# A change to a kernel

A Trainium2 kernel in raw Bass. Each change is traced through the code before it is run; then its result is given, and at the end why.

## The inputs

From the reference program:

~~~python
D_MODEL = 2048
BATCH = 1
SEQ = 256
DEPTH = 1
N_DIFF_HEADS = 8
DIFF_QK_DIM = 64
DIFF_V_DIM = 2 * DIFF_QK_DIM
N_DSA_HEADS = 8
DSA_HEAD_DIM = 128
N_IDX_HEADS = 16
IDX_DIM = 64
INDEX_TOPK = 256
D_FF = ((8 * D_MODEL // 3 + 255) // 256) * 256
ROPE_THETA = 500000.0
ROPE_FRACTION = 4
Q_BLOCK = 128
ADA_CHUNKS = 6
RMS_EPS = 1e-6
DIFF_Q = N_DIFF_HEADS * 2 * DIFF_QK_DIM
DIFF_K = N_DIFF_HEADS * 2 * DIFF_QK_DIM
DIFF_V = N_DIFF_HEADS * DIFF_V_DIM
DSA_Q = N_DSA_HEADS * DSA_HEAD_DIM
DSA_K = DSA_HEAD_DIM
DSA_V = DSA_HEAD_DIM
IDX_Q = N_IDX_HEADS * IDX_DIM
IDX_K = IDX_DIM
IDX_W = N_IDX_HEADS
PROJ_SIZES = (DIFF_Q, DIFF_K, DIFF_V, DSA_Q, DSA_K, DSA_V, IDX_Q, IDX_K, IDX_W)
PROJ_TOTAL = sum(PROJ_SIZES)
MIX_WIDTH = DIFF_V + N_DSA_HEADS * DSA_HEAD_DIM
GRID_W = 64
N_META = 16
EPS = 1e-6
NEG_INF = -1e30
NA_HEADS = 8
NA_HEAD_DIM = 128
NA_WIN_ROWS = 8
NA_WIN_COLS = 16
NA_COL_BLOCK = 16
NA_KEY_COLS = NA_COL_BLOCK + NA_WIN_COLS
MLA_HEADS = 8
MLA_Q_RANK = 512
def setup_inputs(seed=0):
    out = dict(first_inputs(seed))
    for name, value in second_inputs(seed + 1).items():
        if name != "x":
            out[name + "_2"] = value
    return out
def setup_inputs(seed=0):
    import zlib
    import numpy as np
    out = dict(_drawn_inputs(seed))
    spreads = {}
    factors = {'g_ffn_post': 3.429,
     'lambda_q1': 8.0,
     'na_q_g_2': 3.783,
     'na_k_g_2': 3.006,
     'na_meta_bias_2': 11.905,
     'mla_cq_g_2': 4.405,
     'mla_q_g_2': 4.319,
     'mla_k_g_2': 4.763,
     'conv_b_2': 30.433,
     'na_rpb_2': 5.655,
     'na_out_g_2': 2.758,
     'mla_out_g_2': 2.79,
     'ffn_norm_g_2': 4.083}
    for name, (base, spread) in spreads.items():
        noise = np.random.default_rng([zlib.crc32(name.encode()), seed]).standard_normal(out[name].shape)
        drawn = base * np.exp(spread * noise) if base else spread * noise
        out[name] = __import__('jax').numpy.asarray(drawn.astype(out[name].dtype))
    for name, factor in factors.items():
        out[name] = (out[name] * factor).astype(out[name].dtype)
    return out
~~~

## The kernel

This version passes the check below. Parts that the changes do not touch are left out, as marked.

~~~python
from contextlib import ExitStack
import math
import numpy as np
import concourse.bass as bass
from concourse import mybir
from concourse.alu_op_type import AluOpType as ALU
F32 = mybir.dt.float32
F32R = mybir.dt.float32r
I32 = mybir.dt.int32
ACT = mybir.ActivationFunctionType
AX = mybir.AxisListType.X
P = 128
D = 2048
KT = D // P
S = 256
META = 16
N2 = S + META
NC = S + 2
FF = 5632
FT = FF // P
COLS = 512
UK = 4
# ... lines 23 to 31 left out
TOPK = 64
LAM_INIT = 0.8 - 0.6
EPS = 1e-6
# ... lines 35 to 45 left out
V_GAPOST, V_GFPRE, V_GFPOST, V_MIX, V_FFN, V_CONVB = 128, 144, 160, 176, 192, 208
# ... lines 47 to 79 left out
    first = np.clip(q - 8, 0, 48)
# ... lines 81 to 95 left out
BLOCKS_OUT1 = BLOCKS_IN1 + 4
BLOCKS_IN2 = BLOCKS_OUT1 + 22 + 4 + 8
BLOCKS_UP = BLOCKS_IN2 + 8
BLOCKS_NA = BLOCKS_UP + 4
BLOCKS_OUT2 = BLOCKS_NA + 4
BLOCKS_ALL = BLOCKS_OUT2 + 22 + 4
FREED_IN2 = BLOCKS_IN2 - 11
FREED_UP = BLOCKS_UP - 11
FREED_NA = BLOCKS_NA - 11
# ... lines 105 to 109 left out
ADA_ORDER = [0, 4, 1, 5, 2, 6, 3, 7, *range(8, 24)]
# ... lines 111 to 131 left out
class Count:
    def __init__(self, at=0):
        self.at, self.i, self.per = at, None, 0
    def enter(self, i, per):
        self.i, self.per, self.start = i, per, self.at
    def leave(self, times):
        assert self.at - self.start == self.per, (self.at - self.start, self.per)
        self.at, self.i = self.start + self.per * times, None
    def value(self, more=0, every=1):
        n = (self.at + more) // every
        return n if self.i is None or not self.per else n + self.i * (self.per // every)
# ... lines 143 to 146 left out
        self.eng, self.sem, self.n = eng, sem, Count()
    def __call__(self, *links):
        for ins in links:
# ... lines 150 to 152 left out
def program(nc, a):
    with ExitStack() as ctx:
        def sem(name):
            return ctx.enter_context(nc.semaphore(name))
        cursor = [2208]
        def place(name, shape, dt=F32, at=None):
            size = 4 * int(np.prod(shape[1:]))
            if at is None:
                at, cursor[0] = cursor[0], (cursor[0] + size + 31) // 32 * 32
            return nc.alloc_sbuf_tensor_at(name, shape, dt, offset=at)
# ... lines 163 to 171 left out
        x_res = place("x_res", [P, KT, N2])
        x_hi_at = cursor[0]
        x_hi = place("x_hi", [P, KT, N2], F32R)
        x_lo_at = cursor[0]
        x_lo = place("x_lo", [P, KT, N2], F32R)
        branch_f = place("branch_f", [P, KT, S], at=x_hi_at)
# ... lines 178 to 180 left out
        hid_lo = place("hid_lo", [P, FT, S], F32R)
        arena_end = cursor[0]
# ... lines 183 to 190 stand in the diff
        rstd = place("rstd", [P, 4])
        newton = place("newton", [P, 2, 4])
# ... lines 193 to 211 left out
        (mrow, mrow_t, zq, zr), _ = over(acc_at, ("mrow", [8, N2]), ("mrow_t", [P, 3, 8]), ("zq", [P, 8, 8]),
                                         ("zr", [P, 8, 8]))
# ... lines 214 to 225 left out
        (rope_s, rope_c), _ = over(sheets_at, ("rope_s", [P, 2, 2, S]), ("rope_c", [P, 2, 2, S]))
        xtok = place("xtok", [P, 2, D], at=vtok_at)
        (packs, lam_in, pos_i), _ = over(sheets_at, ("packs", [P, 4, P]), ("lam_in", [P, 4, 64]),
                                         ("pos_i", [P, S], I32))
        staged = [place(f"staged{i}", [P, UK * COLS], at=(x_hi_at if i < 4 else arena) + 8192 * (i % 4))
                  for i in range(8)]
        (branch_a, branch_a_ssq), _ = over(arena, ("branch_a", [P, KT, S]),
                                           ("branch_a_ssq", [P, 2, S]))
        branch_f_ssq = place("branch_f_ssq", [P, 2, S], at=x_lo_at + 4 * D)
        res2_ssq = place("res2_ssq", [P, 2, NC], at=arena)
        (proj2, vtok2, sheets2, turned2, na_out, mla_out), end = over(
            arena, ("proj2", [P, 43, N2]), ("vtok2", [P, 3, 8, P]), ("sheets2", [P, 3, 2, N2]),
            ("turned2", [P, 2, 3 * S]), ("na_out", [P, 8, NC]), ("mla_out", [P, 8, NC]))
        assert end <= arena_end, end - arena_end
        sq_wide = place("sq_wide", [P, 7, N2], at=end - 4 * 8 * NC)
        stat2 = place("stat2", [16, 2, N2], at=end - 4 * 2 * 8 * NC - 4 * 2 * 3 * S)
        na_out_ssq = place("na_out_ssq", [P, 2, NC], at=x_hi_at + 4 * 14 * N2)
        mla_out_ssq = place("mla_out_ssq", [P, 2, NC], at=x_hi_at + 4 * 14 * N2)
# ... lines 244 to 246 left out
        (rope_s2, rope_c2), _ = over(arena + 43 * N2 * 4 + 12288, ("rope_s2", [64, 2, N2]),
                                     ("rope_c2", [64, 2, N2]))
        out_tok = place("out_tok", [P, 2, COLS], at=arena)
        bank = [ctx.enter_context(nc.psum_tensor(f"bank{i}", [P, COLS], F32)) for i in range(8)]
# ... lines 251 to 258 left out
        tile_done = sem("tile_done")
        bank_freed = sem("bank_freed")
# ... lines 261 to 276 left out
        n_presum = sem("norm_presummed")
        n_sq, n_col, n_rstd, n_bc, n_app, n_hi, n_lo = (sem("norm_" + s) for s in (
# ... lines 279 to 285 left out
        h_scored, h_masked, h_exp, h_normed, h_turned, h_copied, h_out, h_taken, h_low = (
            sem("head_" + s) for s in ("scored", "masked", "exp", "normed", "turned", "copied", "out", "taken", "low"))
        m_query, m_scored, m_masked, m_exp, m_normed, m_turned, m_copied, m_out, m_taken = (
# ... lines 289 to 294 stand in the diff
        conv_ready, silu_ready, hid_high, hid_low = (sem("conv_ready"), sem("silu_ready"), sem("hidden_high"),
                                                     sem("hidden_low"))
# ... lines 297 to 313 stand in the diff
            at["split"] += len(uses) if split else 0
        def g_col(v, rows=P):
            return vec[0:rows, v:v + 1]
        def one(rows=P):
            return cst[0:rows, C_ONE:C_ONE + 1]
# ... lines 319 to 325 left out
        norm("attn_pre", S, D, [[x_res[:, t, 0:S] for t in range(KT)]],
             [(0, x_res[:, t, 0:S], gain[:, 0, t:t + 1], x_hi[:, t, 0:S], x_lo[:, t, 0:S],
               mod[:, SH_A + t:SH_A + t + 1]) for t in range(KT)], True, given=x_sum)
        norm("diff", S, P, [[dout[:, h, :]] for h in range(8)],
# ... lines 330 to 344 stand in the diff
                   proj2[:, first_tile + t, :]) for t in range(4)])
        latents = [proj2[:, T2_CQ + t, :] for t in range(6)]
        norm("latent", N2, 512, [latents[0:4], latents[4:6] * 2],
# ... lines 348 to 363 stand in the diff
            if g < 8:
# ... lines 365 to 371 stand in the diff
            if name == "diff":
                return bank[4 + g // 2][0:rows, S * (g % 2):S * (g % 2) + n]
# ... lines 374 to 376 left out
        def norm_end(name, what):
            n = norms[name]
            return n["first"][what] + {"norm": 1, "group": len(n["groups"]), "use": len(n["uses"]),
                                       "split": len(n["uses"]), "col": 1 if n["presum"] is not None else
                                       sum(len(g) for g in n["groups"]) + (n["shared"] is not None)}[what]
# ... lines 382 to 398 left out
        def rope_at(buf, r, src):
            rows, width = src.shape[0], int(np.prod(src.shape[1:]))
# ... lines 401 to 404 left out
        K16 = [(4 * q, 4) for q in range(4)]
        K_O = K16[2:] + K16[:2]
        K44 = [(4 * q, 4) for q in range(8)] + [(32 + 3 * q, 3) for q in range(4)]
        FOUR = [P] * 4
# ... lines 409 to 412 left out
        def unit(w, k, c0, nc_=COLS):
            k0, nk = k
# ... lines 415 to 418 left out
        def _(sp):
# ... lines 420 to 431 left out
            def loop(times, per, body):
                with sp.Fori(0, times) as i:
                    u.enter(i, per)
                    body(i)
                    u.leave(times)
# ... lines 437 to 458 left out
            def out1(i, ahead):
                for q in range(4):
                    ada(q, (i + ADA_OUT1) * COLS)
                    if q < 3:
                        load(*unit("w_o", K_O[q + 1], i * COLS))
                load(*ahead)
# ... lines 465 to 476 left out
            def down(w, i, ahead):
                for k in K44[1:]:
                    load(*unit(w, k, i * COLS))
                if ahead:
                    load(*ahead)
# ... lines 482 to 515 left out
        def _(pool):
# ... lines 517 to 520 left out
            added_up = Count()
            chain = Chain(pool, pool_chain)
            def presum_start(name):
                both = norms[name]["presum"]
                pool.memset(both[:, 0, :], 0.0).then_inc(n_presum, 1)
                added_up.at += 1
            def presum(name, src):
                both, n = norms[name]["presum"], norms[name]["n"]
                pool.wait_ge(n_presum, added_up.value())
                chain(pool.tensor_tensor(both[:, 1, 0:n], src, src, ALU.mult))
                pool.tensor_tensor(both[:, 0, 0:n], both[:, 0, 0:n], both[:, 1, 0:n], ALU.add).then_inc(n_presum, 1)
# ... lines 532 to 545 stand in the diff
                        pool.wait_ge(hid_high, (i + before) * 4 + m + 1)
                        hi, lo = (x[:, bass.ds(i * 4 + m, 1), :].rearrange("p a n -> p (a n)")
                                  for x in (hid_hi, hid_lo))
                        pool.tensor_tensor(lo, gpad[:, m, 0:S], hi, ALU.subtract).then_inc(hid_low, 1)
# ... lines 550 to 574 left out
            def rotate_cos(which, after):
                steps, first = TURNS[which]
                after()
                for j, (src, _, cos, _, _, _) in enumerate(steps):
# ... lines 579 to 581 left out
                    pool.tensor_tensor(rope_at(rope_buf(which, 1, src), r, src), src, cos,
# ... lines 583 to 588 stand in the diff
            for r, (src, sin, cos, _, _, _) in enumerate(turns1):
# ... lines 590 to 623 left out
            for k in range(6):
                pool.wait_ge(lat_high, k + 1)
                pool.tensor_tensor(x_lo[:, 8 + k, :], latents[k], x_hi[:, 8 + k, :], ALU.subtract).then_inc(lat_low, 1)
# ... lines 627 to 633 stand in the diff
            presum_heads("na_out", na_out, 16, 2)
# ... lines 635 to 638 left out
            rotate_cos("query", lambda: pool.wait_ge(bank_freed, 4 + 4 * (FREED_IN2 + 4)))
            pool.wait_ge(tile_done, 4 + 4 * BLOCKS_UP)
# ... lines 641 to 651 left out
        def _(act):
            d, su, t, ad, ur = Count(), Count(), Count(4), Count(), Count()
            def split(width=UK * COLS, skip=0, used=0, tiles=None):
# ... lines 655 to 664 left out
            def quarters(name, last=4):
                return lambda j: highs(name, 4 * j - 4, 4 * j) if j <= last else None
# ... lines 667 to 673 left out
            def take(m, fn, inc=1):
                act.wait_ge(tile_done, t.value(m + 1))
                fn(bank[m]).then_inc(bank_freed, inc)
            def loop(times, pers, body):
                pers = (pers[0], pers[0] - pers[0] // pers[4], *pers[1:4])
                counts = (d, su, t, ad, ur)
                with act.Fori(0, times) as i:
                    for c, per in zip(counts, pers):
                        c.enter(i, per)
                    body(i)
                    for c in counts:
                        c.leave(times)
# ... lines 686 to 742 left out
            def square_into(name, j, src):
                n, ring = norms[name], square_ring(name)
                slots = ring.shape[1]
                read = n["first"]["col"] + max(j - slots + 1, 0)
                if read:
                    act.wait_ge(n_col, read)
                act.activation(ring[0:src.shape[0], j % slots, 0:n["n"]], src, ACT.Square).then_inc(n_sq, 1)
            def squares(name, after=None, part=None):
                n = norms[name]
                j = n["first"]["sq"]
                shared = [[n["shared"]]] if n["shared"] is not None else []
                for g, group in enumerate(n["groups"] + shared):
                    for k, src in enumerate(group):
                        if part is not None and g != part:
                            j += 1
                            continue
                        if after:
                            after(j - n["first"]["sq"])
                        square_into(name, j - n["first"]["sq"], src)
                        j += 1
# ... lines 763 to 881 left out
            def heads(g0, g1):
                exps(g0)
                for g in range(g0, g1):
# ... lines 885 to 897 left out
                        take_out(g - 1)
# ... lines 899 to 917 stand in the diff
                    act.wait_ge(hid_low, i * 4 + m + 1)
                    take(m, lambda b: act.activation(gpad[:, m, 0:S], b[:, 0:S], ACT.Silu))
                t.at += 4
                if with_ada:
                    take_ada(bank[7][:, 0:4])
                split_block(4)
                for m in range(4):
                    act.wait_ge(up_freed, 4 + i * 4 + m + 1)
                    act.activation(hid_hi[:, bass.ds(i * 4 + m, 1), :].rearrange("p a n -> p (a n)"),
                                   gpad[:, m, 0:S], ACT.Copy).then_inc(hid_high, 1)
                t.at += 4
            mlp1(0, quarters("ffn_pre"))
            loop(4, (8, 8, 1, 12, 4), lambda i: mlp1(i + 1, with_ada=True))
            loop(6, (8, 8, 0, 8, 4), lambda i: mlp1(i + 5))
# ... lines 932 to 950 stand in the diff
                               accum_out=mstat[:, 1:2]).then_inc(m_exp, 1)
            def meta_turned(q):
# ... lines 953 to 955 left out
                act.activation(mrow_t[0:META, 2, :], bank[6][0:META, 16:24], ACT.Copy).then_inc(m_copied, 1)
# ... lines 957 to 1020 left out
            heads(24, 32)
# ... lines 1022 to 1027 stand in the diff
                    act.wait_ge(hid_low, (i + 11) * 4 + m + 1)
                    act.wait_ge(tile_done, t.value(m + 1))
                    act.activation(gpad[:, m, 0:1], bank[m][:, S:S + 1], ACT.Copy)
                    act.activation(gpad[:, m, 1:S + 1], bank[m][:, 0:S], ACT.Copy).then_inc(bank_freed, 1)
# ... lines 1032 to 1063 left out
        def _(dve):
# ... lines 1065 to 1073 left out
            def loop(times, pers, body):
                counts = (d, ur, chain.n)
                with dve.Fori(0, times) as i:
                    for c, per in zip(counts, pers):
                        c.enter(i, per)
                    body(i)
                    for c in counts:
                        c.leave(times)
# ... lines 1082 to 1126 left out
            def statistics(name, half=None):
                n = norms[name]
# ... lines 1129 to 1135 stand in the diff
                    v, h = (x[0:groups, 0:cols] for x in ((stat2[:, 0, :], stat2[:, 1, :]) if square_ring(name) is sq_wide
                                                          else (tmp[:, 0, :], tmp[:, 1, :])))
                    y = rstd_rows[0:groups, 0:cols]
                if half != 1:
                    if n["given"] is not None:
# ... lines 1141 to 1147 stand in the diff
                                                   ALU.add)]
                        if last:
                            links.append(dve.tensor_scalar(v[0:last, full:k], bank[7][0:last, full:k], 1.0 / n["dim"],
                                                           EPS, ALU.mult, ALU.add))
                        chain(*links)
                    else:
                        dve.wait_ge(n_col, norm_end(name, "col"))
                        if first["split"] and square_ring(name) is sq:
                            dve.wait_ge(n_lo, first["split"])
                        chain(dve.tensor_scalar(v, sum_bank(name)[0:groups, 0:cols], 1.0 / n["dim"], EPS, ALU.mult,
# ... lines 1158 to 1160 left out
                for it in range(3):
# ... lines 1162 to 1165 left out
                    ins = dve.scalar_tensor_tensor(y, h, 1.5, y, ALU.add, ALU.mult)
                    if it == 2:
# ... lines 1168 to 1174 stand in the diff
                    _, _, _, hi, lo, shift = n["uses"][k]
                    dve.wait_ge(n_hi, first["split"] + k + 1)
                    t = tmp[:, (first["split"] + k) % 2, 0:n["n"]]
                    if shift is None:
                        dve.tensor_tensor(lo, t, hi, ALU.subtract).then_inc(n_lo, 1)
                    else:
                        dve.scalar_tensor_tensor(lo, t, shift, hi, ALU.add, ALU.subtract).then_inc(n_lo, 1)
                seen = -1
                for k, use in list(enumerate(n["uses"]))[k0:k1]:
                    g, src, gcol = use[0:3]
                    if g != seen:
                        dve.wait_ge(n_bc, first["group"] + (g | 1 if name == "diff" else g) + 1)
                        seen = g
                    if n["split"] and first["split"] + k >= 2:
                        dve.wait_ge(n_lo, first["split"] + k - 1)
                    rows = src.shape[0]
# ... lines 1191 to 1196 stand in the diff
                    low(k1 - 1)
            statistics("attn_pre")
# ... lines 1199 to 1201 left out
            def quarters(name, last=4):
                return lambda q: apply(name, 4 * q, 4 * q + 4) if q < last else None
            def ada_beside(s, q):
# ... lines 1205 to 1208 left out
                else:
                    before = ada_unit_at(s, q - 1)
# ... lines 1211 to 1382 left out
            def out1(i, before=None):
                for q in range(4):
                    if before:
                        before(q)
                    ada_unit(q, i + ADA_OUT1)
                    rest()
            out1(0, lambda q: apply("diff", 4 * q - 4, 4 * q) if q in (1, 2) else None)
            loop(3, (4, 8, 12), lambda i: out1(i + 1))
            modulation(32, 80, 20)
            chain(dve.tensor_tensor(gain[:, 1, :], mod[:, GT_A:GT_A + KT], vec[:, V_GAPOST:V_GAPOST + KT], ALU.mult))
# ... lines 1393 to 1399 stand in the diff
                    if before:
                        before(q)
                    if ada_block is not None and q < 4:
                        ada_unit(q, ada_block)
                    rest()
                for m in range(4):
                    dve.wait_ge(tile_done, (BLOCKS_OUT1 + 2) * 4 + i * 8 + m + 1)
                    dve.tensor_tensor(gpad[:, m, 0:S], bank[4 + m][:, 0:S], gpad[:, m, 0:S], ALU.mult).then_inc(
                        up_freed, 1)
# ... lines 1409 to 1411 left out
            def down1(i):
                for j in range(1, 13):
                    rest(3 * COLS if 8 <= j < 12 else UK * COLS)
            loop(4, (12, 12, 0), down1)
# ... lines 1416 to 1422 stand in the diff
                    dve.wait_ge(bias_turned, j + 1)
                    dst = bias_na[:, :, :, :].rearrange("p h r c -> p (h r) c")[:, 8 * j:8 * j + 8, :]
                    dve.tensor_tensor(dst, bank[4 + j % 2][:, :].rearrange("p (r c) -> p r c", r=8),
                                      cst[:, C_COL:C_COL + 64].unsqueeze(1).broadcast_to([P, 8, 64]),
                                      ALU.add).then_inc(bias_ready, 1)
# ... lines 1428 to 1577 left out
            def mlp2(i, before=None):
# ... lines 1579 to 1616 left out
        def _(pe):
            d, t, up, ur = Count(), Count(), Count(), Count()
            def loop(times, pers, body):
                with pe.Fori(0, times) as i:
                    for c, per in zip((d, t, ur, up), (*pers, 0)[0:4]):
                        c.enter(i, per)
                    body(i)
# ... lines 1624 to 1630 stand in the diff
                    if ready:
                        ready(j)
                    pe.wait_ge(raw_free[ur.at % RAW], ur.rounds())
                    wh, wl_ = (w[ps][:, 0:nk * width].rearrange("p (k c) -> p k c", k=nk) for w in (w_hi, w_lo))
                    for m, r in enumerate(rows):
                        if j == 0:
                            free, c_ = (up_freed, up) if base else (bank_freed, t)
                            pe.wait_ge(free, c_.value(m + 1))
                            if bank7 is not None and m == 3:
                                pe.wait_ge(ada_copied, bank7)
                        c = slice(cols[m], cols[m] + r)
# ... lines 1642 to 1647 stand in the diff
                            ins = pe.matmul(out, wl_[:, k, c], hi(k0 + k), start=False, stop=z)
                        if j == len(units) - 1:
                            ins.then_inc(tile_done, 1 if m < len(rows) - 1 else 5 - len(rows))
# ... lines 1651 to 1659 left out
            def xs(n):
                return (lambda k: x_hi[:, k, 0:n]), (lambda k: x_lo[:, k, 0:n])
# ... lines 1662 to 1701 left out
            def ada_sum(b, out=bank[4]):
                pe.wait_ge(raw_free[(ur.at - 1) % RAW], ur.value(3, RAW))
                pe.wait_ge(ada_copied, b)
                for j in range(4):
                    ins = pe.matmul(out[:, j:j + 1], ada_acc[:, P * j:P * j + P], one(), start=True, stop=True)
                ins.then_inc(ada_cols, 1)
# ... lines 1708 to 1719 stand in the diff
                    if name in ("mla_q", "mla_k"):
                        pe.wait_ge(n_rstd, first["norm"])
                    elif first["use"]:
                        pe.wait_ge(n_app, first["use"])
# ... lines 1724 to 1734 left out
                    if n["shared"] is not None:
                        pe.wait_ge(n_sq, j + 1)
                        rows = n["shared"].shape[0]
                        pe.matmul(sum_bank(name)[0:groups, 0:cols], one(rows).broadcast_to([rows, groups]),
                                  ring[0:rows, (j - first["sq"]) % ring.shape[1], 0:cols], start=False,
                                  stop=True).then_inc(n_col, 1)
            def spread(name, g0=0, g1=None):
                n = norms[name]
                first, cols, width, groups = n["first"], n["n"], blocks(n["n"]), len(n["groups"])
                used = [u[0] for u in n["uses"]]
                pe.wait_ge(n_rstd, first["norm"] + 1)
# ... lines 1746 to 1752 stand in the diff
                    else:
                        ins = pe.matmul(spread_row(name, g, P, cols), ident[0:groups, g:g + 1].broadcast_to([groups, P]),
                                        rstd_rows[0:groups, 0:cols], start=True, stop=True)
                    ins.then_inc(n_bc, 1)
            def sums(name):
                collect(name)
                spread(name)
            def quarters(name, skip=0):
                n = norms[name]
                def ready(j):
                    if j >= skip:
                        pe.wait_ge(n_lo, n["first"]["split"] + 4 * (j - skip) + 4)
                return ready
            def rotate_rows(r):
                src, _, _, rot, _, dst = turns1[r]
# ... lines 1768 to 1780 left out
            for u in range(44):
# ... lines 1782 to 1790 left out
                if n == 7:
                    s = ADA_IN1 + 2 * part + 1
                    last = ada_unit_at(s, 3)
# ... lines 1794 to 1972 left out
            def diff_normed(j):
                if j == 1:
                    spread("diff")
                elif j > 1:
                    pe.wait_ge(n_lo, norms["diff"]["first"]["split"] + 4 * (j - 1))
            def out1(i, ready=None):
                dense(K_O, FOUR, *xs(S), S, step=2, ready=ready)
                ada_sum(i + ADA_OUT1)
            pe.wait_ge(ada_copied, ADA_OUT1)
            ur.at = UNIT_OUT1
            out1(0, diff_normed)
# ... lines 1984 to 2012 stand in the diff
                pe.wait_ge(m_query, q + 1)
# ... lines 2014 to 2016 left out
                if q:
                    for h in range(8):
# ... lines 2019 to 2027 stand in the diff
                        if j >= 2:
# ... lines 2029 to 2045 left out
                elif i == 7 and q == 3:
                    pe.wait_ge(bank_freed, 4 + 4 * (FREED_IN2 - 1))
                    pe.wait_ge(m_masked, 1)
# ... lines 2049 to 2055 stand in the diff
            pe.wait_ge(n_app, norm_end("latent", "use"))
            heads(16, 24)
            def rotate2(r):
                src, _, _, rot, _, dst = (turns2k + turns2q)[r - len(turns1)]
# ... lines 2060 to 2112 left out
            for i in range(4):
                dense(K16[0:2], FOUR, *xs(NC), NC, ready=lambda q: out2_beside(i, q))
            pe.wait_ge(n_app, norm_end("mla_k", "use"))
# ... lines 2116 to 2132 stand in the diff
                    pe.wait_ge(y_copied, q - 1)
                for j in range(4):
# ... lines 2135 to 2137 left out
INPUTS = ["x", "c", "positions", "w_ada", "b_ada", "g_attn_pre", "g_attn_post", "g_ffn_pre", "g_ffn_post", "w_in",
# ... lines 2139 to 2142 left out
def kernel(**inputs):
# ... lines 2144 to 2147 left out
    given = {name: np.ascontiguousarray(inputs[name]) for name in INPUTS}
# ... lines 2149 to 2156 left out
~~~

## The check

Each version is built for the chip and then run in the instruction-level simulator with its race detector on. The run must end, and the outputs must be finite and agree with the reference within bounds. A version can fail by a data race, a semaphore race, a deadlock, NaN or inf, wrong values, a read of memory that it has not written, or a refusal by the build. The simulator fills memory that was never written with NaN and refuses most reads of bytes that still belong to an earlier tile. The race detector takes semaphore waits and drains, with what follows from them, as order. Queue order serves between TensorE's matmuls and transposes, except in the row-tile case below; on another engine it does not order a compute instruction's write after an earlier compute instruction's read, whatever the distance. It also counts as data races, when nothing orders them, two engines on one PSUM bank and 32-partition quadrant, reads included; two matmuls from different row tiles of one tiling mode into one bank and quadrant; and two Pool instructions in which different Q7 cores both read or both write the same 16 partitions, the cores being counted from each operand's start partition. A wait on an engine's compute instruction covers its earlier compute instructions. Most reads of SBUF or PSUM bytes last written under another tensor's name are refused, padding included.

## Change 1, to the kernel above

~~~diff
--- before.py
+++ after.py
@@ -183,8 +183,12 @@
         cst = place("cst", [P, C_WIDTH])
         vec = place("vec", [P, 4 * P])
         mod = place("mod", [P, 96])
+        sq_at = cursor[0]
         sq = place("sq", [P, 2, N2])
+        tmp_at = cursor[0]
         tmp = place("tmp", [P, 2, N2])
+        assert tmp_at == sq_at + 4 * 2 * N2
+        sq4 = place("sq4", [P, 4, N2], at=sq_at)
         csilu = place("csilu", [P, KT])
         gain = place("gain", [P, 2, KT])
         lamv = place("lamv", [P, 8])
@@ -289,6 +293,7 @@
             sem("meta_" + s) for s in ("query", "scored", "masked", "exp", "normed", "turned", "copied", "out",
                                        "taken"))
         added = sem("added")
+        added_dve = sem("added_by_vector")
         lat_high, lat_low = sem("latent_high"), sem("latent_low")
         rq_turned = sem("query_rstd_turned")
         rq_ready = sem("query_rstd_ready")
@@ -297,17 +302,22 @@
         bias_turned, bias_ready, kpe_ready = sem("bias_turned"), sem("bias_ready"), sem("kpe_ready")
         y_turned, y_copied, y_out = sem("y_turned"), sem("y_copied"), [sem("y_out0"), sem("y_out1")]
         dve_chain, pool_chain = sem("dve_chain"), sem("pool_chain")
+        DVE_ADDS = (1, 4, 7, 10, 13)
+        def added_before(t):
+            return sum(k not in DVE_ADDS for k in range(t))
         SH_A, SC_A, GT_A, SH_F, SC_F, GT_F = (KT * j for j in range(6))
         def blocks(n):
             return [(b, min(P, n - b)) for b in range(0, n, P)]
         norms, at = {}, dict(sq=0, col=0, presum=0, norm=0, group=0, use=0, split=0)
-        def norm(name, n, dim, groups, uses, split=False, presum=None, given=None, shared=None):
+        def norm(name, n, dim, groups, uses, split=False, presum=None, given=None, shared=None, direct=0,
+                 column=False):
             norms[name] = dict(n=n, dim=dim, groups=groups, uses=uses, split=split, presum=presum, given=given,
-                               shared=shared, first=dict(at))
+                               shared=shared, direct=direct, column=column or presum is not None or given is not None,
+                               first=dict(at))
             tiles = 0 if given is not None else sum(len(g) for g in groups) + (shared is not None)
-            at["sq"] += 0 if presum is not None else tiles
+            at["sq"] += direct if presum is not None else tiles
             at["col"] += 1 if presum is not None else tiles
-            at["presum"] += 1 + tiles if presum is not None else 0
+            at["presum"] += 1 + tiles - direct if presum is not None else 0
             at["norm"] += 1
             at["group"] += len(groups) if uses else 0
             at["use"] += len(uses)
@@ -330,15 +340,16 @@
              [(h, dout[:, h, :], lamv[:, 7:8], x_hi[:, h, 0:S], x_lo[:, h, 0:S], None) for h in range(8)], True)
         norm("attn_post", S, D, [[branch_a[:, t, :] for t in range(KT)]],
              [(0, branch_a[:, t, :], gain[:, 1, t:t + 1], branch_a[:, t, :]) for t in range(KT)], False,
-             branch_a_ssq)
+             branch_a_ssq, direct=4)
         norm("ffn_pre", S, D, [[x_res[:, t, 0:S] for t in range(KT)]],
              [(0, x_res[:, t, 0:S], gain[:, 0, t:t + 1], x_hi[:, t, 0:S], x_lo[:, t, 0:S],
-               mod[:, SH_F + t:SH_F + t + 1]) for t in range(KT)], True)
+               mod[:, SH_F + t:SH_F + t + 1]) for t in range(KT)], True, column=True)
         norm("ffn_post", S, D, [[branch_f[:, t, :] for t in range(KT)]],
              [(0, branch_f[:, t, :], gain[:, 1, t:t + 1], branch_f[:, t, :]) for t in range(KT)], False,
-             branch_f_ssq)
+             branch_f_ssq, direct=4)
         norm("mix", N2, D, [[x_res[:, t, :] for t in range(KT)]],
-             [(0, x_res[:, t, :], g_col(V_MIX + t), x_hi[:, t, :], x_lo[:, t, :], None) for t in range(KT)], True)
+             [(0, x_res[:, t, :], g_col(V_MIX + t), x_hi[:, t, :], x_lo[:, t, :], None) for t in range(KT)], True,
+             column=True)
         for part, first_tile in (("na_q0", 0), ("na_q1", 4), ("na_k0", 8), ("na_k1", 12)):
             norm(part, N2, P, [[proj2[:, first_tile + t, :]] for t in range(4)],
                  [(t, proj2[:, first_tile + t, :], g_col(V_NAQ if first_tile < 8 else V_NAK),
@@ -348,16 +359,16 @@
              [(t // 4, latents[t], g_col(V_CQG + t if t < 4 else V_CKVG + t - 4), latents[t]) for t in range(6)])
         norm("na_out", NC, 1024, [[na_out[:, t, :] for t in range(8)]],
              [(0, na_out[:, t, :], g_col(V_NAOUT + t), x_hi[:, t, 0:NC], x_lo[:, t, 0:NC], None)
-              for t in range(8)], True, na_out_ssq)
+              for t in range(8)], True, na_out_ssq, direct=1)
         norm("mla_q", N2, 192, [[qn(h), qr(h)] for h in range(8)], [])
         norm("mla_k", N2, 192, [[kn(h)] for h in range(8)],
              [u for h in range(8) for u in ((h, kn(h), g_col(V_MKN), kn(h)), (h, kpg, one(64), kr(h)))], shared=kpe)
         norm("mla_out", NC, 1024, [[mla_out[:, t, :] for t in range(8)]],
              [(0, mla_out[:, t, :], g_col(V_MLAOUT + t), x_hi[:, 8 + t, 0:NC], x_lo[:, 8 + t, 0:NC], None)
-              for t in range(8)], True, mla_out_ssq)
+              for t in range(8)], True, mla_out_ssq, direct=1)
         norm("ffn2", NC, D, [[x_res[:, t, 0:NC] for t in range(KT)]],
              [(0, x_res[:, t, 0:NC], g_col(V_FFN + t), x_hi[:, t, 0:NC], x_lo[:, t, 0:NC], None)
-              for t in range(KT)], True, res2_ssq)
+              for t in range(KT)], True, res2_ssq, direct=4)
         def value_bank(v):
             return bank[2 + 4 * (v % 2)] if v < 9 else bank[6 + v % 2]
         def out_bank(g):
@@ -365,7 +376,7 @@
                 return bank[3]
             return bank[1 if g % 2 else 3] if g < 16 else bank[4 * (g % 2) + 3]
         def square_ring(name):
-            return sq_wide if norms[name]["n"] == N2 and name != "mix" else sq
+            return sq if name == "diff" else sq_wide if norms[name]["n"] == N2 and name != "mix" else sq4
         def sum_bank(name):
             return bank[5 if name == "diff" else 7]
         def spread_row(name, g, rows, n):
@@ -532,14 +543,14 @@
                 added_up.at += 1
             def presum_blocks(name, buf, freed):
                 n = norms[name]["n"]
-                with pool.Fori(0, 4) as i:
+                with pool.Fori(0, 3) as i:
                     added_up.enter(i, 4)
                     chain.n.enter(i, 4)
                     for m in range(4):
                         pool.wait_ge(bank_freed, 4 + 4 * freed + i * 4 + m + 1)
                         presum(name, buf[:, bass.ds(i * 4 + m, 1), 0:n].rearrange("p a n -> p (a n)"))
-                    added_up.leave(4)
-                    chain.n.leave(4)
+                    added_up.leave(3)
+                    chain.n.leave(3)
             def hidden_lows(before):
                 with pool.Fori(0, 11) as i:
                     for m in range(4):
@@ -583,6 +594,8 @@
                                        ALU.mult).then_inc(r_cos, 1)
             def add_branch(name, branch, first):
                 for t in range(KT):
+                    if t in DVE_ADDS:
+                        continue
                     pool.wait_ge(n_app, norms[name]["first"]["use"] + t + 1)
                     pool.tensor_tensor(x_res[:, t, 0:S], x_res[:, t, 0:S], branch[:, t, :],
                                        ALU.add).then_inc(added, 1)
@@ -627,7 +640,7 @@
             def presum_heads(name, out, g0, meta):
                 presum_start(name)
                 pool.wait_ge(m_taken, meta)
-                for h in range(8):
+                for h in range(7):
                     pool.wait_ge(h_taken, g0 + h + 1)
                     presum(name, out[:, h, :])
             pool.wait_ge(tile_done, 4 + 4 * BLOCKS_IN2)
@@ -899,19 +912,37 @@
                     if g >= 16 and g == g0:
                         meta_turned(g0 // 8 - 2)
                 take_out(g1 - 1)
+                if g1 > 16:
+                    name, out = ("na_out", na_out) if g1 == 24 else ("mla_out", mla_out)
+                    act.wait_ge(h_taken, g1)
+                    act.wait_ge(m_taken, g1 // 4 - 4)
+                    square_into(name, 0, out[:, 7, :])
             heads(0, 16)
             ur.at, ad.at = UNIT_OUT1, ADA_OUT1
             split(tiles=0)
-            def out1(i, before=None):
+            def take_branch(branch, i, m, ssq):
+                if ssq:
+                    act.wait_ge(tile_done, t.value(m + 1))
+                    square_into(ssq, m, bank[m][:, 0:S])
+                take(m, lambda b: act.activation(branch[:, bass.ds(i * 4 + m, 1), :].rearrange(
+                    "p a n -> p (a n)"), b[:, 0:S], ACT.Copy))
+            def out1(i, before=None, ssq=None):
                 split_block(4, skip=1, before=before)
                 for m in range(4):
-                    take(m, lambda b: act.activation(branch_a[:, bass.ds(i * 4 + m, 1), :].rearrange(
-                        "p a n -> p (a n)"), b[:, 0:S], ACT.Copy))
+                    take_branch(branch_a, i, m, ssq)
                 t.at += 4
                 take_ada()
             out1(0, lambda j: highs("diff", 4 * j - 8, 4 * j - 4) if j in (2, 3) else None)
-            loop(3, (4, 4, 1, 8, 4), lambda i: out1(i + 1))
-            squares("ffn_pre", lambda j: act.wait_ge(added, j + 1))
+            loop(2, (4, 4, 1, 8, 4), lambda i: out1(i + 1))
+            out1(3, ssq="attn_post")
+            def squares_of_sums(name, before):
+                def after(t):
+                    if t in DVE_ADDS:
+                        act.wait_ge(added_dve, before * len(DVE_ADDS) + DVE_ADDS.index(t) + 1)
+                    else:
+                        act.wait_ge(added, before * (KT - len(DVE_ADDS)) + added_before(t) + 1)
+                squares(name, after)
+            squares_of_sums("ffn_pre", 0)
             def mlp1(i, before=None, with_ada=False):
                 split_block(4, skip=1 if with_ada else 0, before=before)
                 for m in range(4):
@@ -932,19 +963,20 @@
             act.wait_ge(tile_done, 4 + 4 * (BLOCKS_OUT1 + 22))
             act.dma_start(xmeta[0:1, :], a["meta_tokens_2"][META - 1:META, :]).then_inc(meta_in, 16)
             act.dma_start(xmeta[1:META, :], a["meta_tokens_2"][0:META - 1, :]).then_inc(meta_in, 16)
-            def down1(i):
+            def down1(i, ssq=None):
                 split_block(12)
                 for m in range(4):
-                    take(m, lambda b: act.activation(branch_f[:, bass.ds(i * 4 + m, 1), :].rearrange(
-                        "p a n -> p (a n)"), b[:, 0:S], ACT.Copy))
+                    take_branch(branch_f, i, m, ssq)
                 t.at += 4
-            loop(4, (12, 4, 0, 12, 12), down1)
+            down1(0)
             for g in range(KT // 8):
                 act.wait_ge(x_turned, 8 + g + 1)
                 act.activation(x_res[:, 8 * g:8 * g + 8, S:N2], bank[5 + g % 2][:, 0:8 * META].rearrange(
                     "p (t n) -> p t n", t=8), ACT.Copy).then_inc(x_copied, 1)
+            loop(2, (12, 4, 0, 12, 12), lambda i: down1(i + 1))
+            down1(3, ssq="ffn_post")
             act.wait_ge(x_copied, 10)
-            squares("mix", lambda j: act.wait_ge(added, KT + j + 1))
+            squares_of_sums("mix", 1)
             def meta_exp(q, n):
                 act.wait_ge(m_masked, q + 1)
                 act.activation(mrow[:, 0:n], mrow[:, 0:n], ACT.Exp, bias=mstat[:, 0:1],
@@ -1022,6 +1054,10 @@
             out2(0, lambda q: highs("mla_out", 4 * q - 4, 4 * q))
             for i in range(1, 4):
                 out2(i)
+            act.wait_ge(n_lo, norm_end("mla_out", "split"))
+            for m in range(4):
+                act.wait_ge(bank_freed, 4 + 4 * (FREED_NA + 3) + m + 1)
+                square_into("ffn2", m, x_res[:, 12 + m, 0:NC])
             def mlp2(i, before=None):
                 split_block(4, before=before)
                 for m in range(4):
@@ -1129,7 +1165,7 @@
                 first, cols, groups = n["first"], n["n"], len(n["groups"])
                 if n["given"] is not None:
                     v, h, y = newton[:, 0, 0:2], newton[:, 1, 0:2], rstd[:, 0:2]
-                elif n["presum"] is not None:
+                elif n["column"]:
                     k = len(blocks(cols))
                     v, h, y = newton[:, 0, 0:k], newton[:, 1, 0:k], rstd[:, 0:k]
                 else:
@@ -1141,7 +1177,7 @@
                         dve.wait_ge(x_summed, 2)
                         dve.wait_ge(cleared, 3)
                         chain(dve.tensor_scalar(v, n["given"][:, :], 1.0 / n["dim"], EPS, ALU.mult, ALU.add))
-                    elif n["presum"] is not None:
+                    elif n["column"]:
                         dve.wait_ge(n_col, norm_end(name, "col"))
                         full, last = cols // P, cols % P
                         links = [dve.tensor_scalar(v[:, 0:full], bank[7][:, 0:full], 1.0 / n["dim"], EPS, ALU.mult,
@@ -1168,7 +1204,7 @@
                         ins.then_inc(n_rstd, 1)
                     else:
                         chain(ins)
-            def apply(name, k0=0, k1=None):
+            def apply(name, k0=0, k1=None, add=False):
                 n = norms[name]
                 first, k1 = n["first"], len(n["uses"]) if k1 is None else k1
                 def low(k):
@@ -1191,6 +1227,10 @@
                     dst = tmp[:, (first["split"] + k) % 2, 0:n["n"]] if n["split"] else use[3]
                     dve.scalar_tensor_tensor(dst, src, gcol, spread_row(name, g, rows, n["n"]), ALU.mult,
                                              ALU.mult).then_inc(n_app, 1)
+                    if add and k - 1 in DVE_ADDS:
+                        dve.wait_ge(n_app, first["use"] + k)
+                        dve.tensor_tensor(x_res[:, k - 1, 0:S], x_res[:, k - 1, 0:S], n["uses"][k - 1][1],
+                                          ALU.add).then_inc(added_dve, 1)
                     if n["split"] and k > k0:
                         low(k - 1)
                 if n["split"]:
@@ -1393,7 +1433,7 @@
             chain(dve.scalar_tensor_tensor(gain[:, 0, :], mod[:, SC_F:SC_F + KT], 1.0, vec[:, V_GFPRE:V_GFPRE + KT],
                                            ALU.add, ALU.mult))
             statistics("attn_post")
-            apply("attn_post")
+            apply("attn_post", add=True)
             statistics("ffn_pre")
             def mlp1(i, before=None, ada_block=None):
                 for q in range(8):
@@ -1416,7 +1456,7 @@
             modulation(80, 96, 24)
             chain(dve.tensor_tensor(gain[:, 1, :], mod[:, GT_F:GT_F + KT], vec[:, V_GFPOST:V_GFPOST + KT], ALU.mult))
             statistics("ffn_post")
-            apply("ffn_post")
+            apply("ffn_post", add=True)
             statistics("mix")
             def bias_tiles(j0):
                 for j in (j0, j0 + 1):
@@ -1624,7 +1664,7 @@
                     for c in (d, t, ur, up):
                         c.leave(times)
             def dense(units, rows, hi, lo, n, cols=None, width=COLS, step=1, last_unit=True, base=0, ready=None,
-                      bank7=None):
+                      bank7=None, tile_ready=None):
                 cols = cols or [P * m for m in range(len(rows))]
                 for j, (k0, nk) in enumerate(units):
                     ps = d.at % SPLIT
@@ -1642,6 +1682,8 @@
                         out = bank[base + m][0:r, 0:n]
                         for k in range(nk):
                             a0 = j == 0 and k == 0
+                            if tile_ready and m == 0:
+                                pe.wait_ge(n_lo, norms[tile_ready]["first"]["split"] + 4 * j + k + 1)
                             z = j == len(units) - 1 and k == nk - 1
                             pe.matmul(out, wh[:, k, c], hi(k0 + k), start=a0, stop=False)
                             pe.matmul(out, wh[:, k, c], lo(k0 + k), start=False, stop=False)
@@ -1708,12 +1750,23 @@
             def collect(name, part=None):
                 n = norms[name]
                 first, cols, width, groups = n["first"], n["n"], blocks(n["n"]), len(n["groups"])
-                if n["presum"] is not None:
-                    pe.wait_ge(n_presum, first["presum"] + 1 + len(n["groups"][0]))
-                    for b, (b0, bn) in enumerate(width):
-                        ins = pe.matmul(bank[7][0:bn, b:b + 1], n["presum"][:, 0, b0:b0 + bn], one(), start=True,
-                                        stop=True)
-                    ins.then_inc(n_col, 1)
+                if n["column"]:
+                    def columns(x, start, stop):
+                        for b, (b0, bn) in enumerate(width):
+                            ins = pe.matmul(bank[7][0:bn, b:b + 1], x[:, b0:b0 + bn], one(), start=start, stop=stop,
+                                            skip_group_check=True)
+                        return ins
+                    direct = n["direct"] if n["presum"] is not None else len(n["groups"][0])
+                    if n["presum"] is not None:
+                        pe.wait_ge(n_presum, first["presum"] + 1 + len(n["groups"][0]) - direct)
+                        columns(n["presum"][:, 0, :], True, False)
+                    else:
+                        pe.wait_ge(n_rstd, first["norm"])
+                    for k in range(direct):
+                        pe.wait_ge(n_sq, first["sq"] + k + 1)
+                        ins = columns(sq4[:, k % 4, :], n["presum"] is None and k == 0, k == direct - 1)
+                        if n["presum"] is None or k == direct - 1:
+                            ins.then_inc(n_col, 1)
                 else:
                     j, last = first["sq"], first["sq"] + sum(len(g) for g in n["groups"]) - (n["shared"] is None)
                     ring = square_ring(name)
@@ -1746,7 +1799,7 @@
                 for g in range(g0, groups if g1 is None else g1):
                     if g >= 4 and name != "diff":
                         pe.wait_ge(n_app, first["use"] + len([u for u in used if u <= g - 4]))
-                    if n["presum"] is not None or n["given"] is not None:
+                    if n["column"]:
                         for b, (b0, bn) in enumerate(width):
                             ins = pe.matmul(spread_row(name, 0, P, cols)[:, b0:b0 + bn], rstd[0:bn, b:b + 1].broadcast_to([bn, P]),
                                             ident[0:bn, 0:bn], start=True, stop=True)
@@ -1984,29 +2037,34 @@
             loop(3, (4, 4, 8), lambda i: out1(i + 1))
             sums("attn_post")
             sums("ffn_pre")
-            def mlp1(i, ready=None, ada_block=None):
-                dense(K16, FOUR, *xs(S), S, ready=ready, step=1 if ada_block is None else 2)
+            def mlp1(i, tile_ready=None, ada_block=None):
+                dense(K16, FOUR, *xs(S), S, tile_ready=tile_ready, step=1 if ada_block is None else 2)
                 if ada_block is not None:
                     pe.wait_ge(up_freed, up.value(4))
                     ada_sum(ada_block, bank[7])
                 dense(K16, FOUR, *xs(S), S, base=4, bank7=None if ada_block is None else ada_block + 1)
-            mlp1(0, quarters("ffn_pre"))
+            mlp1(0, "ffn_pre")
             loop(4, (8, 4, 12, 4), lambda i: mlp1(i + 1, ada_block=i + ADA_MLP1))
             loop(6, (8, 4, 8, 4), lambda i: mlp1(i + 5))
-            pe.wait_ge(hid_low, 4 + FT)
             def down(i, **more):
                 dense(K44, FOUR, lambda k: hid_hi[:, k, :], lambda k: hid_lo[:, k, :], S, **more)
-            loop(4, (12, 4, 12), down)
-            sums("ffn_post")
+            def hidden_ready(before):
+                def ready(j):
+                    k0, nk = K44[j]
+                    pe.wait_ge(hid_low, 4 + before + k0 + nk)
+                return ready
+            down(0, ready=hidden_ready(0))
             pe.wait_ge(meta_in, 32)
-            pe.wait_ge(n_app, norm_end("ffn_post", "use"))
             for g in range(KT // 8):
                 for j in range(8):
                     c = P * (8 * g + j)
                     ins = pe.transpose(bank[5 + g % 2][:, META * j:META * j + META], xmeta[:, c:c + P],
                                        ident[0:META, 0:META])
                 ins.then_inc(x_turned, 1)
+            loop(3, (12, 4, 12), down)
+            collect("ffn_post")
             pe.wait_ge(x_copied, 10)
+            spread("ffn_post")
             sums("mix")
             V2 = [proj2[:, T2_V + h, :] for h in range(8)]
             def meta_scores(q, n, out):
@@ -2019,9 +2077,7 @@
                         ins = pe.matmul(out[0:8, 0:n], zr[0:64, h, :], kr(h), start=False, stop=h == 7)
                 ins.then_inc(m_scored, 1)
             def in2_beside(i, q):
-                if i == 0:
-                    pe.wait_ge(n_lo, norms["mix"]["first"]["split"] + 4 * q + 4)
-                elif i == 1 and q:
+                if i == 1 and q:
                     if q == 1:
                         pe.wait_ge(bias_in, 16 * 16)
                     for j in (2 * q - 2, 2 * q - 1):
@@ -2049,7 +2105,7 @@
                     turn_values(9, V2[0:4], True)
             for i in range(8):
                 dense(K16, TAIL2 if in2_width(i) < COLS else FOUR, *xs(N2), N2, width=in2_width(i),
-                      ready=lambda q: in2_beside(i, q))
+                      ready=lambda q: in2_beside(i, q), tile_ready="mix" if i == 0 else None)
             pe.wait_ge(bank_freed, 4 + 4 * FREED_IN2)
             turn_values(13, V2[4:8], True)
             pe.wait_ge(v_copied, 17)
@@ -2116,17 +2172,17 @@
             meta_scores(1, N2, bank[7])
             heads(24, 32)
             sums("mla_out")
-            dense(K16[2:4], FOUR, *xs(NC), NC, ready=quarters("mla_out"))
+            dense(K16[2:4], FOUR, *xs(NC), NC, tile_ready="mla_out")
             for i in range(1, 4):
                 dense(K16[2:4], FOUR, *xs(NC), NC)
             sums("ffn2")
-            def mlp2(i, ready=None):
-                dense(K16, FOUR, *xs(NC), NC, ready=ready)
+            def mlp2(i, tile_ready=None):
+                dense(K16, FOUR, *xs(NC), NC, tile_ready=tile_ready)
                 dense(K16, FOUR, *xs(S), S, base=4)
-            mlp2(0, quarters("ffn2"))
+            mlp2(0, "ffn2")
             loop(10, (8, 4, 8, 4), lambda i: mlp2(i + 1))
-            pe.wait_ge(hid_low, 4 + 2 * FT)
-            loop(4, (12, 4, 12), down)
+            down(0, ready=hidden_ready(FT))
+            loop(3, (12, 4, 12), down)
             pe.wait_ge(bank_freed, 4 + 4 * FREED_ALL)
             for q in range(8):
                 if q >= 2:
~~~

### Trace

1. The hunks, in order.
 - `sq4` [P,4,N2] is laid over `sq` and `tmp`, so slots 0-1 are `sq` and slots 2-3 are `tmp`.
 - New semaphore `added_dve`. `DVE_ADDS` = 1, 4, 7, 10, 13.
 - `norm` gains `direct` and `column`. The `sq` and `presum` totals change.
 - attn_post, ffn_post and ffn2 get direct=4. na_out and mla_out get direct=1. ffn_pre and mix become column norms.
 - `square_ring` gives `sq4` for all but diff and the wide norms.
 - Pool presums 3 blocks instead of 4, or 7 heads instead of 8, and skips the adds in `DVE_ADDS`.
 - ACT squares the last tiles itself, and `out1`/`down1` are peeled. The meta copy moves after `down1(0)`.
 - DVE adds five tiles per branch and takes column statistics for ffn_pre and mix.
 - PE: `tile_ready` waits per tile, `collect` accumulates columns in bank 7, the `hid_low` wait is split by unit, and the transposes move after `down(0)`.

2. Space and aliasing. N2 = 272. `sq` takes 4*2*272 = 2176 bytes, a multiple of 32, so `tmp_at == sq_at + 2176` holds. `sq4` is 4352 bytes, exactly the pair.
 Can ACT write `sq4` slots 2-3 while `tmp` is live? For attn_post, `out1(3)` first waits `tile_done`. Those products follow PE's waits on diff's `n_lo`, the last use of `tmp`. For ffn2, ACT waits `n_lo` at `norm_end("mla_out", "split")`. In the other direction, `apply` writes `tmp` after `statistics` waited for every `n_col`. Ordered both ways.

3. Ring reuse in `square_into`. There are 4 slots, and ffn_pre with j=0..3 waits only `first["col"]`. j=4 waits first+1 and j=15 waits first+12. PE increments `n_col` once per k for a norm without presum, so j=4 reuses slot 0 after k=0 has been read. A direct norm uses j=0..3 (na_out and mla_out only j=0) and increments `n_col` once, matching `at["col"] += 1`.

4. Presum counts. attn_post: memset 1 + 3*4 = 13, and PE waits first + 1 + 16 - 4 = first + 13. na_out: 1 + 7 = 8, and PE waits first + 1 + 8 - 1 = first + 8. Both are reachable.

5. Split adds. Pool makes 16 - 5 = 11 increments of `added` per branch and DVE makes 5 of `added_dve`. ACT for t=0 waits `added` 1. For t=1 it waits `added_dve` 1. For t=15, `added_before(15)` = 10, so it waits 11. In the mix pass t=15 waits 22 and t=13 waits `added_dve` 10. The DVE add for tile 13 runs at k=14 after `n_app` first+14, which completes the scaled tile. Tile 13 is below 15, so no add is lost. Later reads of `x_res` by `apply` follow `n_col`, which follows the squares. No race here.

6. ACT's last head square. It waits `h_taken` 24 and `m_taken` 24//4-4 = 2, the values Pool used for na_out; for g1=32 they are 32 and 4. The incrementing lines of `m_taken` are left out.

7. The peeled loops. ACT `out1`: 1+2+1 = 4. `down1`: 1+2+1. PE `down`: 1+3. The counts stay sequential. In `hidden_ready`, j=0 waits 4+4 and j=11 waits 4+41+3 = 48 = 4+44. Do the transposes into banks 5 and 6 meet DVE's reads of up results? `hid_low` 48 follows `hid_high`, which follows `up_freed`, so those reads are over. ACT copies after `down1(0)`, and PE transposes after `down(0)` without needing ACT's later blocks. There is no cycle.

8. `tile_ready`: for j=0, k=0 it waits split+1, and for j=3, k=3 split+16. mla_out uses K16[2:4], whose first tile is x_hi 8 and whose first use is also split+1. Later m rows follow the m=0 waits on the same queue.

9. The new `columns` in `collect`. Does more than one accumulation group stay open in bank 7? For attn_post, n=256, `blocks` = (0,128),(128,128). `columns(n["presum"][:, 0, :], True, False)` issues
 - b=0: `bank[7][0:128, 0:1]`, start=True, holding the sum of tiles 0..11 for tokens 0-127;
 - b=1: `bank[7][0:128, 1:2]`, start=True.
 The Trainium skill's PSUM page states that such a first matmul clears the written bits of the whole 2 KiB bank on every quadrant its output touches, leaving the data. b=1 touches all four quadrants, so it clears the bit of column 0 and sets its own.

10. Continue with k=0 of the direct tiles, start=False. Into column 0 the bit is clear, so the product overwrites: tiles 0..11 are lost, and the bit is set. Into column 1 the bit is set, so it adds. k=1..3 add in both. Final column 0 = squares of tiles 12..15 only; column 1 = all 16. The old code had a single start-and-stop product per column, so nothing accumulated after a clear. `skip_group_check=True` changes no bits.

11. Same trace for ffn_pre, which has no presum. At k=0 both columns start, at k=1 column 0 is overwritten, and tile 0's squares are missing. For mix, blocks are 128, 128, 16; the third start clears quadrant 0 again, so column 1 also loses tile 0 on partitions 0-31. For na_out, column 0 keeps only head 7, one of eight.

12. Effect. `statistics("attn_post")` scales column 0 by 1/2048 after a sum over about a quarter of the channels, so rstd for tokens 0-127 is about twice too large. The branch enters `x_res` doubled. na_out comes out about sqrt(8) too large for tokens 0-127. Everything remains finite and positive, so no NaN arises from this.

13. Could an order or build fault come first? PE-only writes in bank 7 keep queue order, and DVE reads after `n_col`. The start=False operand addresses written memory. The operands are fp32 in SBUF with a fp32 PSUM output, legal for TensorE.

14. Weighing: the waits and counts traced in steps 2 to 8 hold, apart from lines left out. The loss in steps 9 to 12 occurs on every schedule and hits half the tokens strongly. The forecast is finite but wrong outputs.

Verdict before the run: it gives wrong values (chance of passing: 10 in 100).

### Result

The version failed with a data race.

~~~text
RaceCondition: Single-core race (core 0)
READ(branch_f_60) without proper synchronization with prior op WRITE(branch_f_60) which is Activation instruction #671, but this READ is only synchronized with Activation instructions through #670.
Prior Instruction I-3299 : ACT Activation wait:S[tile_done]>=300 out=[dt.float32@branch_f_60_set+3840:[[4096, 128], [1, 256]]] in=[dt.float32@bank3_set:[[512, 128], [1, 256]], 0, 1, 0] func=ActivationFunctionType.Copy  update:S[bank_freed]++1
Current Instruction I-6069 : DVE TensorScalarPtr out=[dt.float32@branch_f_60_set+3840:[[4096, 128], [1, 256]]] in=[dt.float32@branch_f_60_set+3840:[[4096, 128], [1, 256]], dt.float32@gain_71_set+31:[[32, 128], [1, 1]], dt.float32@bank5_set:[[512, 128], [1, 256]]] op0=AluOpType.mult reverse0=False op1=AluOpType.mult reverse1=False apply_transpose=False is_tensor_scalar_addr=False is_scalar_tensor_tensor=True is_tensor_tensor_scan=False negate_second_output=False  update:S[norm_applied]++1
~~~

## Trying a fix

DVE's in-place scaling of `branch_f` tile 15 (offset 3840 = 15*256) is ordered only after ACT #670, not after copy #671 from bank 3. In `take_branch`, `square_into` comes first and raises `n_sq`; the copy follows and raises only `bank_freed`. The chain `n_sq`, PE's columns, `n_col`, DVE therefore ends at the square. Before the change Pool's presum waited for every copy. DVE must wait for 4 + 4*(FREED_IN2 - 8), the count before the eight in2 blocks. That wait belongs before the apply, leaving the statistics unchanged. The attn_post apply was not reported; the ada work after its copies likely orders it. Steps 9 to 11 name a separate printed fault: each column's start clears its neighbours' bits. It is mended too, with only b == 0 starting.

~~~diff
--- before.py
+++ after.py
@@ -1457,4 +1457,5 @@
             chain(dve.tensor_tensor(gain[:, 1, :], mod[:, GT_F:GT_F + KT], vec[:, V_GFPOST:V_GFPOST + KT], ALU.mult))
             statistics("ffn_post")
+            dve.wait_ge(bank_freed, 4 + 4 * (FREED_IN2 - 8))
             apply("ffn_post", add=True)
             statistics("mix")
@@ -1754,5 +1755,5 @@
                     def columns(x, start, stop):
                         for b, (b0, bn) in enumerate(width):
-                            ins = pe.matmul(bank[7][0:bn, b:b + 1], x[:, b0:b0 + bn], one(), start=start, stop=stop,
+                            ins = pe.matmul(bank[7][0:bn, b:b + 1], x[:, b0:b0 + bn], one(), start=start and b == 0, stop=stop,
                                             skip_group_check=True)
                         return ins
~~~

The wait covers the copy of tile 15, and later `bank_freed` increments come from in2 products that need mix's `n_lo`, hence after this wait. In `columns`, b=0 spans 128 partitions, so its start clears all quadrants and the other columns overwrite first, then add. The risks are an off count, a stall if FREED_IN2 - 8 is not the end of down, and a race or slip in left-out lines that the first failure hid. A pass is more likely than not. Chance of passing: 70 in 100.

The patched version failed with a data race.

~~~text
PsumBankConflict: PSUM bank conflict (core 0): PE WRITE(bank7) and the earlier Activation READ(bank7) both use PSUM bank 7, partitions 0-31, and nothing orders them: the earlier instruction is Activation instruction #964 and engine PE is only synchronized with Activation instructions through #963. Two engines may not access one 2048-byte PSUM bank within the same 32-partition quadrant at the same time, reads included and whether or not their bytes overlap (here partitions 0-127 on Activation and 0-127 on PE): the bank is one single-ported RAM per partition and the hardware does not arbitrate. On trn2 the NEFF runs to completion and NRT reports TRAINIUM_NC_ERROR_TYPE_PSUM_COLLISION (NRT_EXEC_COMPLETED_WITH_ERR, code 1004), a colliding read can return corrupted data and a colliding Activation or DVE write is mostly dropped; measured for every pairing of a PE write, an Activation read or write and a DVE read or write in one block, clean across quadrants and across banks. Order the two with a semaphore wait, or put them on different banks. (neuron-cc's scheduler fences such pairs, in a p
~~~

### A second try, on top of the first

The race on `branch_f` is gone; another that it hid now shows. ACT #964 reads bank 7, and PE, ordered only after ACT #963, writes it next. `out_bank` puts odd heads from 17 on in bank 7, so #964 is likely the take of head 31, issued by the left-out `take_out`. Before the change Pool's presum waited `h_taken` for all eight heads, and `n_presum` passed that on. Now Pool stops at seven, yet `collect` writes `columns(n["presum"][:, 0, :], True, False)` after `n_presum` alone; its `n_sq` wait comes afterwards. ACT's head square waits `h_taken` and `m_taken` at the old full counts. PE must wait for the first direct square before its first column. Placed in `collect`, this mends head 31 of mla_out.

~~~diff
--- before.py
+++ after.py
@@ -1761,4 +1761,5 @@
                     if n["presum"] is not None:
                         pe.wait_ge(n_presum, first["presum"] + 1 + len(n["groups"][0]) - direct)
+                        pe.wait_ge(n_sq, first["sq"] + 1)
                         columns(n["presum"][:, 0, :], True, False)
                     else:
~~~

The square follows the last head's copy on ACT, after the waits on `h_taken` and `m_taken`, so `n_sq` orders every earlier ACT read of bank 7 before PE's first column. No cycle arises: a direct square in slots 0 to 3 waits only for columns of earlier norms, and the loop already waits for the same count. The remaining risk is a later race or a numerical fault, in ffn2 or the left-out lines, that has not yet been reached. Chance of passing: 72 in 100.

The patched version passed the check.

The run confirms both added waits as real order: it cures the two races. The values agree with `start and b == 0` in place, but the run without it stopped at the race, so none shows that it was needed; the patched version was not run on a chip. That #964 is the take of head 31 is inferred, since the lines of `take_out` are left out. Its "waits only for columns of earlier norms" is false: direct squares also wait on `h_taken`, `tile_done` or `bank_freed`.

## Why change 1 failed

In the passing kernel, Pool's `presum_blocks` ran `pool.Fori(0, 4)` and waited on `bank_freed` for all sixteen Copies before `n_presum`. The change cut this to three blocks, so nothing ordered DVE's scaling of `branch_f` tile 15 after its Copy.

The rule comes from the message and the check: a wait on an engine's compute instruction covers that instruction and the engine's earlier compute instructions, not its later ones. The Trainium skill's architecture page calls engines independent and unsynced access a real hazard. Whether a chip would show damage was not run.

The second fault has the rule of the bank: two engines may not use one PSUM bank and quadrant without order between them, whichever bytes they touch. The Trainium skill's PSUM page states that such a pair, when the two access the bank at the same time, raises an error and can return wrong data. `presum_heads` with `range(8)` had kept PE out until the last head was taken.

The trace in hindsight. The trace never asked who orders DVE's read of tile 15 after ACT's Copy. Step 4 recounted `n_presum` ("1 + 3*4 = 13", "1 + 7 = 8") but did not list the `bank_freed` wait lost with the fourth block, nor the `h_taken` wait lost with the eighth head. Step 6 matched the values of ACT's head square to Pool's without asking whether PE still waits for them before its first write.

Step 13 asked whether an order fault could come first and listed PE's writes and DVE's reads in bank 7. It left out ACT's reads of odd heads there, so its implied answer of no is false. Step 14's forecast of a run that ends with finite, wrong outputs is false as well.

The same ACT order exists for `branch_a`, where `take_ada()` follows the Copies. That likely covers it through DVE's later waits, which are left out; the patched version passed without a wait there.

Steps 9 to 12 describe another fault that rests on the PSUM page: interleaved starts in bank 7 clear each other's bits. The first run stopped at the race, and both tries already carried the mend, so its wrong values were never run. The patched version lets only the first column start.

To carry over. When a presum over the last tiles is replaced by direct squares, list every wait that the presum passed on: check what now orders the copy into SBUF before its reader, and the last read of a PSUM bank before the next write. A semaphore on a square issued before the copy does not cover that copy.
